# A change to a kernel

A Trainium2 kernel in raw Bass. Each change is traced through the code before it is run; then its result is given, and at the end why.

## The inputs

From the reference program:

~~~python
D_MODEL = 1024
BATCH = 1
SEQ = 256
DEPTH = 1
N_RET_HEADS = 8
RET_HEAD_DIM = D_MODEL // N_RET_HEADS
RET_WIDTH = N_RET_HEADS * RET_HEAD_DIM
RET_CHUNK = 128
ROPE_BASE = 10000.0
CONV_WIDTH = D_MODEL
CONV_GROUPS = 8
CONV_K = 3
FFN_HIDDEN = -(-8 * D_MODEL // (3 * 256)) * 256
EPS = 1e-6
N_MOD = 6
IN_SPLITS = [RET_WIDTH, RET_WIDTH, RET_WIDTH, RET_WIDTH,
             CONV_WIDTH, CONV_WIDTH, CONV_WIDTH,
             D_MODEL, D_MODEL]
IN_COLS = sum(IN_SPLITS)
DEPTH_2 = 2
CHUNK = 64
N_MIXERS = 2
N_RWKV = (DEPTH_2 + 1) // 2
N_MLSTM = DEPTH_2 // 2
NEG = -1e30
RW_HEAD = 64
RW_HEADS = D_MODEL // RW_HEAD
LORA_W = 64
LORA_A = 64
LORA_G = 160
RW_SEGS = (D_MODEL, LORA_W, D_MODEL, D_MODEL, LORA_A, LORA_G)
RW_IN = sum(RW_SEGS)
GN_EPS = 64e-5
ML_HEADS = 8
ML_QK = D_MODEL // 2 // ML_HEADS
ML_V = D_MODEL // ML_HEADS
ML_QKW = 2 * ML_HEADS * ML_QK
ML_VW = ML_HEADS * ML_V
ML_IN = ML_QKW + 2 * ML_VW + 2 * ML_HEADS
CONV_W = 4
GATE_CAP = 15.0
def setup_inputs(seed=0):
    out = dict(first_inputs(seed))
    for name, value in second_inputs(seed + 1).items():
        if name != "x":
            out[name + "_2"] = value
    return out
def setup_inputs(seed=0):
    import zlib
    import numpy as np
    out = dict(_drawn_inputs(seed))
    spreads = {}
    factors = {'ada_b': 3.178,
     'norm_mix_g': 8.0,
     'norm_ffn_g': 64.0,
     'final_norm_g': 2.8,
     'rw_w2_2': 8.0,
     'rw_a0_2': 8.0,
     'rw_k_k_2': 46.748,
     'rw_k_a_2': 23.237,
     'rw_gn_w_2': 31.853,
     'rw_gn_b_2': 64.0,
     'ml_conv_b_2': 8.0,
     'ml_b_i_2': 64.0,
     'ml_hn_w_2': 35.489,
     'ret_w_out': 4.312}
    for name, (base, spread) in spreads.items():
        noise = np.random.default_rng([zlib.crc32(name.encode()), seed]).standard_normal(out[name].shape)
        drawn = base * np.exp(spread * noise) if base else spread * noise
        out[name] = __import__('jax').numpy.asarray(drawn.astype(out[name].dtype))
    for name, factor in factors.items():
        out[name] = (out[name] * factor).astype(out[name].dtype)
    return out
~~~

## The kernel

This version passes the check below. Parts that the changes do not touch are left out, as marked.

~~~python
from contextlib import ExitStack
import concourse.bass as bass
import numpy as np
from concourse import mybir
F32 = mybir.dt.float32
F32R = mybir.dt.float32r
I32 = mybir.dt.int32
ALU = mybir.AluOpType
ACT = mybir.ActivationFunctionType
P = 128
D = 1024
T = 256
NF = D // P
PLANE = NF * T
FFN = 2816
NH = FFN // P
EPS = 1e-6
GN_EPS = 64e-5
KAPPA = float(np.exp(-0.5))
CH = 64
LEVELS = 5
CAP = 15.0
RING = 4
KT = 4
COLS = 512
SLOT = KT * COLS
NPLANES = 15
C_ID, C_ONE, C_BLK, C_MASK, C_LVL = 0, 128, 256, 384, 640
C_CAUS = C_LVL + 128 * (LEVELS + 1)
C_FREQ = C_CAUS + P
C_ZERO = C_FREQ + 2
NCONST = C_ZERO + 64
TWO_PI = (6.28125, 0.0019350051879882812, 3.019916050561733e-07)
VECS = [("c", 8), ("c_2", 8), ("ada_b", 48), ("ada_b_2", 96), ("norm_mix_g", 8), ("norm_ffn_g", 8),
# ... lines 35 to 37 left out
VOFF = {}
# ... lines 39 to 42 left out
NVEC = _n
# ... lines 44 to 69 left out
def build(nc, d):
    ctx = ExitStack()
    with ctx:
        def sb(name, shape, dt=F32):
            return ctx.enter_context(nc.sbuf_tensor(name, shape, dt))
        sems = {}
        def S(name):
            if name not in sems:
                sems[name] = ctx.enter_context(nc.semaphore(name))
            return sems[name]
# ... lines 80 to 82 left out
        X = sb("X", [P, NF, T])
# ... lines 84 to 87 left out
        nscale = sb("nscale", [P, NF])
# ... lines 89 to 95 left out
        for first, n in ((0, 1), (1, 1), (2, 1), (3, 1), (4, 1), (5, 1), (2, 3), (5, 3)):
            with ExitStack() as at_plane:
                if first:
                    at_plane.enter_context(nc.sbuf_tensor(f"below{first}_{n}", [P, first, PLANE], F32))
                parts_r[first, n] = at_plane.enter_context(nc.sbuf_tensor(f"parts{first}_{n}", [P, n, PLANE], F32R))
        arena = sb("arena", [P, NPLANES, PLANE])
        acc = [ctx.enter_context(nc.psum_tensor(f"acc{b}", [P, 1024], F32)) for b in range(2)]
        aux = [ctx.enter_context(nc.psum_tensor(f"aux{b}", [P, 512], F32)) for b in range(4)]
        def pl(i):
            return arena[:, i, :].rearrange("p (f t) -> p f t", t=T)
        def plr(i):
            return parts_r[i, 1][:, 0, :].rearrange("p (f t) -> p f t", t=T)
        def bcast(ap, n):
            return ap.rearrange("p (a t) -> p a t", a=1).to_broadcast([ap.shape[0], n, ap.shape[1]])
        def cc(o, n=P):
            return cst[:, o:o + n]
        def V(name, i=0, n=1, rows=P):
            return vec[0:rows, VOFF[name] + i:VOFF[name] + i + n]
# ... lines 114 to 116 left out
        def wait_filled(e, kind, name):
            a, n = (acc_jobs, 2) if kind == "acc" else (aux_jobs, 4)
            a = a[name]
            e.wait_ge(S(f"{kind}_filled{a % n}"), a // n + 1)
            return (acc if kind == "acc" else aux)[a % n]
        def drained(kind, name):
            a, n = (acc_jobs, 2) if kind == "acc" else (aux_jobs, 4)
            return S(f"{kind}_drained{a[name] % n}")
        def wait_drained(e, kind, name):
            a, n = (acc_jobs, 2) if kind == "acc" else (aux_jobs, 4)
            a = a[name]
            e.wait_ge(S(f"{kind}_drained{a % n}"), a // n + 1)
# ... lines 129 to 134 left out
        def add_slot(kind, dst, srcs):
            slots.append((kind, dst, srcs))
            return len(slots) - 1
        def landed(e, j):
            n = sum(len(slots[i][2]) for i in range(j % RING, j + 1, RING))
            e.wait_ge(S(f"w_landed{j % RING}"), 16 * n)
        def rows_of(w, k0, n, c0, ncols):
            return (P, 0, n, ncols, w[k0 * P:(k0 + n) * P, c0:c0 + ncols].rearrange("(k p) n -> p k n", p=P))
        def ada_half():
            g, half = len(ada_slots) // 2, len(ada_slots) % 2
            if g < 36:
                w = (d["ada_w"][0], d["ada_w_2"][0], d["ada_w_2"][1])[g // 12]
                ada_slots.append(add_slot("ada", None, [rows_of(w, KT * half, KT, (g % 12) * COLS, COLS)]))
        def ahead(name, n):
            j, n_split, n_ada = job_last[name], 0, 0
            while j + 1 < len(slots) and n_split < n:
                kind = slots[j + 1][0]
                if kind == "ada" and n_ada == 1:
                    break
                n_split += kind == "split"
                n_ada += kind == "ada"
                j += 1
            return j
        N_FIRST = 4
        def ada_sum(g):
            return arena[:, 10, COLS * g:COLS * (g + 1)] if g < N_FIRST else adaacc[:, :]
        A_IN, B_IN = (0, 1), (2, 3)
        HID_HI, HID_LO = 2, 5
        AR = arena[:, 4:6, :].rearrange("p a n -> p (a n)").rearrange("p (f g r t) -> p f g r t", f=NF, g=2, r=2)
        MM = arena[:, 11:15, :].rearrange("p a n -> p (a n)").rearrange("p (h q) -> p h q", q=512)
        TI = arena[:, 2, :].rearrange("p (h t) -> p h t", t=P)
        TT = arena[:, 3, :].rearrange("p (h t) -> p h t", t=P)
        NM = arena[:, 1, 0:1024].rearrange("p (b n) -> p b n", n=512)
        UU = arena[:, 1, 1024:2048].rearrange("p (b n) -> p b n", n=512)
        BTOK, KTOK = arena[:, 9, 0:1024], arena[:, 9, 1024:2048]
        XSA = arena[:, 2, 0:1024]
        SAT = arena[:, 2, 1024:2048]
# ... lines 172 to 183 left out
        def hid(base):
            return parts_r[base, 3][:, :, :].rearrange("p a n -> p (a n)")[:, 0:NH * T].rearrange(
                "p (f t) -> p f t", t=T)
        def tok(plane):
            return arena[:, plane, :].rearrange("p (g n) -> p g n", g=2)
        FW = [512] * 5 + [256]
        def level_steps(lv):
            steps = [("u", 0), ("u", 1), ("v", 0), ("u", 2), ("v", 1), ("t", 0), ("u", 3), ("v", 2), ("t", 1),
                     ("v", 3), ("t", 2), ("t", 3)]
            return [st for st in steps if lv < LEVELS or st[0] != "t"]
        @block.tensor
        def _(pe):
            n_used, n_hi_used, n_in, n_h = [0], [0], [0], [0]
            def begin(kind, name):
                jobs, n = (acc_jobs, 2) if kind == "acc" else (aux_jobs, 4)
                a = jobs[name] = len(jobs)
                if a >= n:
                    pe.wait_ge(S(f"{kind}_drained{a % n}"), a // n)
                return (acc if kind == "acc" else aux)[a % n], S(f"{kind}_filled{a % n}"), a // n + 1
            def mm(out, lhsT, rhs, start, stop):
                return pe.matmul(out, lhsT, rhs, start=start, stop=stop, skip_group_check=True)
            def ada_reduce(g):
                ps, filled, _ = begin("aux", f"ada{g}")
                pe.wait_ge(S("ada_summed"), g + 1)
                for m in range(4):
                    last = mm(ps[:, m:m + 1], ada_sum(g)[:, m * P:(m + 1) * P], ones[:, 0:1], m == 0, True)
                last.then_inc(filled, 1)
            def new_input(n=NF):
                base = n_in[0]
                n_in[0] += n
                return lambda k: pe.wait_ge(S("in_ready"), base + k + 1)
            def norm_input():
                base = n_h[0]
                n_h[0] += NF
                return (lambda k: pe.wait_ge(S("h_hi"), base + k + 1)), new_input()
# ... lines 219 to 232 left out
                def reduce_ready(before):
                    while 2 * len(streamed) + 1 < len(ada_slots) and ada_slots[2 * len(streamed) + 1] < before:
                        g = len(streamed)
                        streamed.append(g)
                        ada_reduce(g)
                        after_job[name].append(g)
# ... lines 239 to 242 left out
                        pe.wait_ge(S("w_hi"), q + 1)
                        w_h, w_l = whi[:, q % 2, :], wlo[:, q % 2, :]
                        if isinstance(ready, tuple):
                            parts = [(w_h, (x_hi,), ready[0]), (w_l, (x_hi,), None), (w_h, (x_lo,), ready[1])]
                        else:
                            parts = [(w_h, (x_hi, x_lo), ready), (w_l, (x_hi,), None)]
                    else:
                        landed(pe, j)
                        parts = [(ring[:, j % RING, :], (x_hi,), ready)]
                    for i, (wt, xs, wait) in enumerate(parts):
                        if i == 1:
                            if len(parts) == 2:
                                n_hi_used[0] += 1
                                last.then_inc(S("w_hi_used"), 1)
                                hi_used.append((S("w_hi_used"), n_hi_used[0]))
                            reduce_ready(j)
                            if before_end and k0 + n == nk:
                                before_end()
                            pe.wait_ge(S("w_split"), q + 1)
                        for i_m, (off, wd, m) in enumerate(tiles):
                            for k in range(n):
                                if wait and i_m == 0:
                                    wait(k0 + k)
                                rows = P if not srcs or k < len(srcs) - 1 else srcs[-1][0]
                                for x in xs:
                                    o = k * ncols + off
                                    last = mm(ps[0:wd, m * T:(m + 1) * T], wt[0:rows, o:o + wd],
                                              x[0:rows, k0 + k, :],
                                              k0 + k == 0 and i == 0 and x is xs[0] and m % 2 == 0,
                                              k0 + k == nk - 1 and i == len(parts) - 1)
                    if k0 + n < nk:
                        n_used[0] += 1
                        last.then_inc(S("w_used"), 1)
                        end = (S("w_used"), n_used[0])
                    else:
                        last.then_inc(filled, 1)
                        end = (filled, nth)
                    if x_lo is not None and len(parts) == 3:
                        hi_used.append(end)
                    if x_lo is not None:
                        used.append(end)
                    else:
                        freed[j] = end
                job_last[name] = max(j for _, _, j in todo)
                reduce_ready(job_last[name])
                if reuse is None:
                    ada_half()
                return todo[-1][2]
            def norm(i, fs=range(NF)):
                if fs[0] == 0:
                    norm_ps[0] = begin("aux", f"norm{i}")[0:2]
                ps, filled = norm_ps[0]
                for f in fs:
                    pe.wait_ge(S("sq_ready"), NF * i + f + 1)
                    last = mm(ps[:, 0:T], ones, pl(14)[:, f, :], f == 0, f == NF - 1)
                if fs[-1] == NF - 1:
                    last.then_inc(filled, 1)
            norm_ps = [None]
            first_half, second_half = range(NF // 2), range(NF // 2, NF)
            def sums(name, sem, lhsT, plane, j):
                ps, filled, _ = begin("aux", f"{name}{j}")
                pe.wait_ge(S(sem), j + 1)
                mm(ps[:, :], lhsT, arena[:, plane, 512 * j:512 * (j + 1)], True, True).then_inc(filled, 1)
            def to_tokens(name, plane, g, b, waits):
                ps, filled, _ = begin("aux", f"{name}{g}{b}")
                waits()
                for m in range(4):
                    last = pe.matmul(ps[:, m * P:(m + 1) * P], pl(plane)[:, 4 * b + m, g * P:(g + 1) * P], ident,
                                     is_transpose=True, start=m == 0, stop=True, skip_group_check=True)
                last.then_inc(filled, 1)
            def ffn(l, wg, cg, wu, cu, wd, next_norm):
                x = (plr(0), plr(1))
                r = norm_input()
                for c, n in enumerate(FW):
                    stream(f"fg{l}{c}", wg, cg + COLS * c, n, NF, *x, ready=r if c == 0 else None)
                    stream(f"fu{l}{c}", wu, cu + COLS * c, n, NF, *x)
                r = new_input(NH)
                for c in range(2):
                    stream(f"fd{l}{c}", wd, COLS * c, COLS, NH, hid(HID_HI), hid(HID_LO), ready=r if c == 0 else None,
                           before_end=(lambda: norm(next_norm, first_half)) if c == 1 else None)
                norm(next_norm, second_half)
            def pair(name, w, c0, planes, ready=None, next_norm=None):
                for c in range(2):
                    stream(f"{name}{c}", w, c0 + COLS * c, COLS, NF, plr(planes[0]), plr(planes[1]),
                           ready=ready if c == 0 else None,
                           before_end=(lambda: norm(next_norm, first_half)) if next_norm and c == 1 else None)
                if next_norm:
                    norm(next_norm, second_half)
            for half in range(2 * N_FIRST):
                ada_half()
            pe.wait_ge(S("cst_in"), 16)
            for g in range(N_FIRST):
                if g == N_FIRST - 1:
                    norm(0)
                streamed.append(g)
                ada_reduce(g)
            w_in = d["w_in"][0]
            pair("q", w_in, 0, A_IN, norm_input())
            pe.wait_ge(S("cst_in"), 32)
            pair("k", w_in, D, A_IN)
            pair("v", w_in, 2 * D, A_IN)
            pair("g", w_in, 3 * D, A_IN)
            for g in range(2):
                for b in range(2):
                    to_tokens("vt", 4, g, b, lambda: wait_drained(pe, "acc", f"v{b}"))
            pair("b", w_in, 4 * D, A_IN)
            def ret_scores(h):
                ps, filled, _ = begin("aux", f"rs{h}")
                pe.wait_ge(S("roped"), 2)
                mm(ps[:, 0:T], pl(3)[:, h, 0:P], pl(2)[:, h, :], True, True)
                mm(ps[:, T:T + P], pl(3)[:, h, P:T], pl(2)[:, h, P:T], False, True).then_inc(filled, 1)
            def weighted(name, h, w, vplane, sem, n, den):
                ps, filled, _ = begin("aux", f"{name}{h}")
                pe.wait_ge(S(sem), n)
                last = mm(ps[:, 0:T], tok(vplane)[:, 0, h * P:(h + 1) * P], w[:, 0:T], True, False)
                last = mm(ps[:, P:T], tok(vplane)[:, 1, h * P:(h + 1) * P], w[:, T:T + P], False, True)
                if den:
                    last = mm(ps[:, T:2 * T], ones, w[:, 0:T], False, False)
                    last = mm(ps[:, T + P:2 * T], ones, w[:, T:T + P], False, True)
                last.then_inc(filled, 1)
            def ret_y(h):
                if h == 0:
                    for g in range(2):
                        for b in range(2):
                            wait_drained(pe, "aux", f"vt{g}{b}")
                weighted("ry", h, pbuf[:, h % 2, :], 5, "ret_w", h + 1, False)
            ret_scores(0)
            ret_scores(1)
            for n, (c0, nm) in enumerate([(5, "c"), (6, "u")]):
                for c in range(2):
                    stream(f"{nm}{c}", w_in, c0 * D + COLS * c, COLS, NF, plr(0), plr(1))
                    h = 2 * (2 * n + c)
                    ret_y(h)
                    ret_y(h + 1)
                    if h + 2 < NF:
                        ret_scores(h + 2)
                        ret_scores(h + 3)
            stream("ga0", w_in, 7 * D, COLS, NF, plr(0), plr(1))
            for h in range(NF):
                wait_drained(pe, "aux", f"ry{h}")
            for j in range(4):
                sums("rmean", "ry_all", ones, 13, j)
            stream("ga1", w_in, 7 * D + COLS, COLS, NF, plr(0), plr(1))
            for j in range(4):
                sums("rvar", "ret_sq", ones, 14, j)
            pair("gb", w_in, 8 * D, A_IN)
            pair("co", d["conv_w_out"][0], 0, B_IN, new_input())
            pair("ro", d["ret_w_out"][0], 0, A_IN, new_input())
            pair("mo", d["mix_w_out"][0], 0, B_IN, new_input(), 1)
            ffn(0, d["ffn_w_gate"][0], 0, d["ffn_w_up"][0], 0, d["ffn_w_down"][0], 2)
            norm(3)
            w_in = d["rw_w_in_2"][0]
            def small(name, w, c0, ncols, x, ready, tiles):
                stream(name, w, c0, ncols, NF, x, None, ready=ready, tiles=tiles)
            small("wl", w_in, D, 64, pl(0), new_input(), [(0, 64, 0)])
            small("al", w_in, 3 * D + 64, 64, pl(1), new_input(), [(0, 64, 0)])
            four = lambda c: [(c * COLS + m * P, P, m) for m in range(4)]
            for nm, src, w, x in (("w2", "wl", d["rw_w2_2"][0], lora[:, 0:1, :]),
                                  ("a2", "al", d["rw_a2_2"][0], lora[:, 1:2, :]),
                                  ("g2", "gl", d["rw_g2_2"][0], lora[:, 2:4, :])):
                if nm == "g2":
                    pair("r", w_in, 0, (0, 1), new_input())
                    pair("kk", w_in, D + 64, (4, 5), new_input())
                    small("gl", w_in, 3 * D + 128, 160, pl(14), new_input(), [(0, P, 0), (P, 32, 1)])
                    for j in range(4):
                        sums("kkn", "kk_sq", blk, 3, j)
                wait_drained(pe, "acc", src)
                if nm == "g2":
                    srcs = [(P, 0, 1, D, w[0:P, :].rearrange("(k p) n -> p k n", k=1)),
                            (32, D, 1, D, w[P:P + 32, :].rearrange("(k p) n -> p k n", k=1))]
                    nk = 2
                else:
                    srcs = [(64, 0, 1, D, w.rearrange("(k p) n -> p k n", k=1))]
                    nk = 1
                j = stream(nm + "0", w, 0, D, nk, x, None, tiles=four(0), srcs=srcs)
                stream(nm + "1", w, 0, D, nk, x, None, tiles=four(1), srcs=srcs, reuse=j)
            for j in range(4):
                sums("bon", "rk_ready", blk, 11, j)
            pair("vv", w_in, 2 * D + 64, (0, 1), new_input())
            for g in range(2):
                for b in range(2):
                    to_tokens("wt", 11, g, b, lambda: wait_drained(pe, "acc", f"vv{b}"))
            rows = [slice(0, 64), slice(64, 128)]
            bh, kh = pl(7), pl(10)
            for g in range(2):
# ... lines 428 to 537 left out
            def ml_num(h):
                if h == 0:
                    for g in range(2):
                        for b in range(2):
                            wait_drained(pe, "aux", f"mt{g}{b}")
                weighted("nd", h, dbuf[:, 3 + h % 2, :], 6, "ml_w", h + 1, True)
# ... lines 544 to 561 left out
        def _(act):
            count = {}
            def do(ins, sig="act_step"):
                count[sig] = count.get(sig, 0) + 1
                last[0] = sig
                ins.then_inc(S(sig), 1)
            last = [None]
            def fence(sig=None):
                act.wait_ge(S(sig or last[0]), count[sig or last[0]])
            f_ = act.activation
            split_at = [0]
            def pump(upto):
                while split_at[0] < len(split_of) and split_of[split_at[0]] <= upto:
                    q = split_at[0]
                    j = split_of[q]
                    _, _, srcs = slots[j]
                    n = sum(s[2] * s[3] for s in srcs)
                    landed(act, j)
                    if q >= 2:
                        act.wait_ge(*hi_used[q - 2])
                        act.wait_ge(S("w_split"), q - 1)
                    f_(whi[:, q % 2, 0:n], ring[:, j % RING, 0:n], ACT.Copy).then_inc(S("w_hi"), 1)
                    split_at[0] += 1
            def job(name):
                pump(ahead(name, 2))
            def drain(kind, name, out, in_, func, last=True, **kw):
                ins = f_(out, in_, func, **kw)
                if last:
                    ins.then_inc(drained(kind, name), 1)
                else:
                    do(ins)
            def drain4(name, plane, c, func):
                job(name)
                ps = wait_filled(act, "acc", name)
                drain("acc", name, arena[:, plane, 1024 * c:1024 * (c + 1)], ps[:, :], func)
            def squares(i, fs):
                if fs[0] == NF // 2 or len(fs) == NF:
                    load_table(ACT.Sqrt)
                for f in fs:
                    if i:
                        act.wait_ge(S("x_ready"), NF * (i - 1) + f + 1)
                    do(f_(pl(14)[:, f, :], X[:, f, :], ACT.Square), "sq_ready")
            def last_pair(name, i):
                job(f"{name}0")
                squares(i, range(NF // 2))
                job(f"{name}1")
                squares(i, range(NF // 2, NF))
            def norm(i):
                ps = wait_filled(act, "aux", f"norm{i}")
                drain("aux", f"norm{i}", rs[:, :], ps[:, 0:T], ACT.Sqrt, scale=1.0 / D, bias=EPS)
            scaled = [0]
            def shift(l, which, val, planes, sig="h_hi"):
                for f in range(NF):
                    act.wait_ge(S("h_scaled"), NF * scaled[0] + f + 1)
                    out = plr(planes[0])[:, f, :] if planes else pl(val)[:, f, :]
                    do(f_(out, pl(val)[:, f, :], ACT.Identity,
                          bias=mods[:, l, 24 * which + f:24 * which + f + 1]), sig)
                scaled[0] += 1
            def load_table(func):
                do(f_(tiny[:, :], cst[:, C_ONE:C_ONE + 1], func))
            def head_inverse(name, plane, scale, eps):
                for j in range(4):
                    ps = wait_filled(act, "aux", f"{name}{j}")
                    drain("aux", f"{name}{j}", arena[:, plane, 512 * j:512 * (j + 1)], ps[:, :], ACT.Ln,
                          scale=scale, bias=eps)
                for j in range(4):
                    act.wait_ge(drained("aux", f"{name}{j}"), aux_jobs[f"{name}{j}"] // 4 + 1)
                    quarter = arena[:, plane, 512 * j:512 * (j + 1)]
                    do(f_(quarter, quarter, ACT.Exp, scale=-0.5), "head_inv")
            def ffn(l, i):
                for c, n in enumerate(FW):
                    job(f"fg{l}{c}")
                    ps = wait_filled(act, "acc", f"fg{l}{c}")
                    if c >= 2:
                        act.wait_ge(S("prod_ready"), len(FW) * l + c - 1)
                    drain("acc", f"fg{l}{c}", silug[:, c % 2, 0:n // P, :].rearrange("p m t -> p (m t)"),
                          ps[:, 0:2 * n], ACT.Silu)
                    job(f"fu{l}{c}")
                last_pair(f"fd{l}", i)
            act.dma_start(posi, d["positions"].partition_broadcast(P)).then_inc(S("pos_in"), 16)
# ... lines 642 to 658 left out
            def tokens(name, g, b, dst):
                ps = wait_filled(act, "aux", f"{name}{g}{b}")
                drain("aux", f"{name}{g}{b}", dst[:, 512 * b:512 * (b + 1)], ps[:, :], ACT.Copy)
            def ret_drain(h):
                ps = wait_filled(act, "aux", f"ry{h}")
                drain("aux", f"ry{h}", pl(13)[:, h, :], ps[:, 0:T], ACT.Copy)
            for n in range(4):
                if n < 2:
                    drain4(f"c{n}", 8, n, ACT.Copy)
                else:
                    job(f"u{n - 2}")
                ret_drain(2 * n)
                ret_drain(2 * n + 1)
# ... lines 672 to 677 left out
            head_inverse("rvar", 14, 1.0 / P, EPS)
            drain4("gb0", 10, 0, ACT.Sigmoid)
            drain4("gb1", 10, 1, ACT.Sigmoid)
            for nm in ("co", "ro"):
                for c in range(2):
                    job(f"{nm}{c}")
            last_pair("mo", 1)
            norm(1)
# ... lines 686 to 691 left out
            for nm, rws, b, func in (("wl", 64, 0, ACT.Tanh), ("al", 64, 1, ACT.Copy)):
                job(nm)
                ps = wait_filled(act, "acc", nm)
                drain("acc", nm, lora[0:rws, b, :], ps[0:rws, 0:T], func)
            for nm, bias, plane in (("w2", "rw_w0_2", 6), ("a2", "rw_a0_2", 7)):
                for c in range(2):
                    job(f"{nm}{c}")
                    ps = wait_filled(act, "acc", f"{nm}{c}")
                    for m in range(4):
# ... lines 701 to 705 left out
            for j in range(4):
                act.wait_ge(S("kk_raw"), 2 * j + 2)
                do(f_(arena[:, 3, 512 * j:512 * (j + 1)], arena[:, 2, 512 * j:512 * (j + 1)], ACT.Square), "kk_sq")
            job("gl")
            ps = wait_filled(act, "acc", "gl")
            do(f_(lora[:, 2, :], ps[:, 0:T], ACT.Sigmoid))
# ... lines 712 to 734 left out
            def turn(name, g, b):
                ps = wait_filled(act, "aux", name)
                drain("aux", name, TI[:, 4 * b:4 * b + 4, :].rearrange("p h t -> p (h t)"), ps[:, :], ACT.Copy)
# ... lines 738 to 775 left out
            for c in range(2):
                drain4(f"qk{c}", 2, c, ACT.Copy)
            job("gt")
            act.wait_ge(S("gate_b"), 1)
            ps = wait_filled(act, "acc", "gt")
# ... lines 781 to 832 left out
        def _(dve):
            count = {}
            def do(ins, sig="dve_step"):
                count[sig] = count.get(sig, 0) + 1
                last[0] = sig
                ins.then_inc(S(sig), 1)
                return count[sig]
            last = [None]
            def fence(sig=None):
                dve.wait_ge(S(sig or last[0]), count[sig or last[0]])
            tt, ts, stt = dve.tensor_tensor, dve.tensor_scalar, dve.scalar_tensor_tensor
            cp = dve.tensor_copy
            at = [0]
            n_split, n_ada = [0], [0]
            def pump(upto):
                while at[0] <= min(upto, len(slots) - 1):
                    j = at[0]
                    kind, _, srcs = slots[j]
                    if kind == "split":
                        q = n_split[0]
                        n = sum(s[2] * s[3] for s in srcs)
                        dve.wait_ge(S("w_hi"), q + 1)
                        if q >= 2:
                            dve.wait_ge(*used[q - 2])
                        tt(wlo[:, q % 2, 0:n], ring[:, j % RING, 0:n], whi[:, q % 2, 0:n].bitcast(F32),
                           ALU.subtract).then_inc(S("w_split"), 1)
                        freed[j] = (S("w_split"), q + 1)
                        n_split[0] += 1
                    elif kind == "ada":
                        g, half = n_ada[0] // 2, n_ada[0] % 2
                        cs = silu_c[:, (0 if g < 12 else 8) + KT * half:][:, 0:KT]
                        if g == 0 and half == 0:
                            dve.wait_ge(S("c_ready"), 1)
                        landed(dve, j)
                        if half == 0 and g > N_FIRST:
                            wait_filled(dve, "aux", f"ada{g - 1}")
                        for k in range(KT):
                            w = ring[:, j % RING, k * COLS:(k + 1) * COLS]
                            if half == 0 and k == 0:
                                last_ada[0] = (S("dve_step"), do(ts(ada_sum(g), w, cs[:, 0:1], None, ALU.mult)))
                                continue
                            dve.wait_ge(*last_ada[0])
                            sig = "dve_step" if k < KT - 1 else ("ada_half", "ada_summed")[half]
                            n = do(stt(out=ada_sum(g), in0=w, scalar=cs[:, k:k + 1], in1=ada_sum(g),
                                       op0=ALU.mult, op1=ALU.add), sig)
                            last_ada[0] = (S(sig), n)
                        freed[j] = last_ada[0]
                        n_ada[0] += 1
                    at[0] += 1
            last_ada = [None]
            def ada_finish(g):
                ps = wait_filled(dve, "aux", f"ada{g}")
                l, c = g // 12, 4 * (g % 12)
                b = V("ada_b", c, 4) if l == 0 else V("ada_b_2", 48 * (l - 1) + c, 4)
                tt(mods[:, l, c:c + 4], ps[:, 0:4], b, ALU.add).then_inc(drained("aux", f"ada{g}"), 1)
                ada_done[0] = g
            ada_done = [-1]
            def job(name):
                pump(ahead(name, 1))
            def done(name):
                for g in after_job[name]:
                    ada_finish(g)
                pump(ahead(name, 2))
            def mod(l, i, f=0, n=1):
                g = 12 * l + (8 * i + f + n - 1) // 4
                assert g <= ada_done[0], (l, i, g, ada_done[0])
                return mods[:, l, 8 * i + f:8 * i + f + n]
            def mods_ready(l, i):
                g = 12 * l + (8 * i + 7) // 4
                assert g <= ada_done[0]
                wait_drained(dve, "aux", f"ada{g}")
            def to_input(planes, val, f, nhid=None, sig="in_ready"):
                hi, lo = planes
                n = do(cp(hi, val))
                dve.wait_ge(S("dve_step"), n)
                do(tt(lo, val, hi.bitcast(F32), ALU.subtract), sig)
            def plane_input(planes, plane, fs=range(NF)):
                hi, lo, val = plr(planes[0]), plr(planes[1]), pl(plane)
                n = do(cp(hi[:, fs[0], :], val[:, fs[0], :]))
                for f in fs:
                    m = n
                    if f != fs[-1]:
                        n = do(cp(hi[:, f + 1, :], val[:, f + 1, :]))
                    dve.wait_ge(S("dve_step"), m)
                    do(tt(lo[:, f, :], val[:, f, :], hi[:, f, :].bitcast(F32), ALU.subtract), "in_ready")
                fence()
            def norm_scale(i):
                wait_drained(dve, "aux", f"norm{i}")
                do(dve.reciprocal(rs[:, :], rs[:, :]))
                fence()
            def norm_mod(i, l, which, gain, val, planes, sig="in_ready"):
                mods_ready(l, 3 * which + 1)
                sc, sh = mod(l, 3 * which + 1, 0, NF), 3 * which
                if gain:
                    do(stt(out=nscale[:, :], in0=sc, scalar=1.0, in1=V(gain, 0, NF), op0=ALU.add, op1=ALU.mult))
                else:
                    do(ts(nscale[:, :], sc, 1.0, None, ALU.add))
                norm_scale(i)
                for f in range(NF):
                    do(stt(out=pl(val)[:, f, :], in0=X[:, f, :], scalar=nscale[:, f:f + 1], in1=rs[:, :],
                           op0=ALU.mult, op1=ALU.mult), "h_scaled")
                if planes:
                    for f in range(NF):
                        dve.wait_ge(S("h_hi"), norm_mods[0] * NF + f + 1)
                        do(stt(out=plr(planes[1])[:, f, :], in0=pl(val)[:, f, :], scalar=mod(l, sh, f),
                               in1=plr(planes[0])[:, f, :].bitcast(F32), op0=ALU.add, op1=ALU.subtract), "in_ready")
                    norm_mods[0] += 1
                pump(later[0])
            norm_mods, later = [0], [-1]
            def head_center(name, plane, n, sig):
                for j in range(4):
                    ps = wait_filled(dve, "aux", f"{name}mean{j}")
                    y = arena[:, plane, 512 * j:512 * (j + 1)]
                    stt(out=y, in0=ps[:, :], scalar=-1.0 / n, in1=y, op0=ALU.mult, op1=ALU.add)\
                        .then_inc(drained("aux", f"{name}mean{j}"), 1)
            n_head_inv = [0]
            def head_inv_ready():
                n_head_inv[0] += 1
                dve.wait_ge(S("head_inv"), n_head_inv[0])
            def head_scale(plane, sqp):
                for j in range(4):
                    sl = slice(512 * j, 512 * (j + 1))
                    head_inv_ready()
                    do(tt(arena[:, plane, sl], arena[:, plane, sl], arena[:, sqp, sl], ALU.mult))
            def update_x(name, l, i):
                for c in range(2):
                    job(f"{name}{c}")
                    ps = wait_filled(dve, "acc", f"{name}{c}")
                    for m in range(4):
                        f = 4 * c + m
                        do(stt(out=X[:, f, :], in0=ps[:, m * T:(m + 1) * T], scalar=mod(l, i, f), in1=X[:, f, :],
                               op0=ALU.mult, op1=ALU.add), "x_ready")
                    dve_drained(f"{name}{c}")
                    if c == 0:
                        done(f"{name}{c}")
                for g in after_job[f"{name}1"]:
                    ada_finish(g)
                later[0] = ahead(f"{name}1", 2)
            def dve_drained(name):
                dve.wait_ge(S("x_ready"), count["x_ready"])
                dve.sem_inc(drained("acc", name), 1)
            def ffn(l, ml, mw):
                for c, n in enumerate(FW):
                    job(f"fg{l}{c}")
                    done(f"fg{l}{c}")
                    job(f"fu{l}{c}")
                    wait_drained(dve, "acc", f"fg{l}{c}")
                    ps = wait_filled(dve, "acc", f"fu{l}{c}")
                    pr = prod[:, c % 2, 0:n // P, :]
                    tt(pr.rearrange("p m t -> p (m t)"), ps[:, 0:2 * n],
                       silug[:, c % 2, 0:n // P, :].rearrange("p m t -> p (m t)"), ALU.mult)\
                        .then_inc(drained("acc", f"fu{l}{c}"), 1)
                    wait_drained(dve, "acc", f"fu{l}{c}")
                    o = slice(4 * c, 4 * c + n // P)
                    k = do(cp(hid(HID_HI)[:, o, :], pr), "prod_ready")
                    dve.wait_ge(S("prod_ready"), k)
                    for m in range(n // P):
                        do(tt(hid(HID_LO)[:, 4 * c + m, :], pr[:, m, :],
                              hid(HID_HI)[:, 4 * c + m, :].bitcast(F32), ALU.subtract), "in_ready")
                    done(f"fu{l}{c}")
                update_x(f"fd{l}", ml, mw)
            def skip(names):
                for n in names:
                    job(n)
                    done(n)
            pump(2 * N_FIRST - 3)
            for g in range(N_FIRST - 1):
                ada_finish(g)
            pump(2 * N_FIRST - 1)
            ada_finish(N_FIRST - 1)
            norm_mod(0, 0, 0, "norm_mix_g", 13, A_IN)
            pump(9)
            dve.wait_ge(S("pos_in"), 16)
            dve.wait_ge(S("cst_in"), 32)
            scr = pl(9)
            do(cp(scr[:, 0, :], posi))
            fence()
            do(ts(scr[:, 0, :], scr[:, 0, :], cc(C_FREQ, 1), None, ALU.mult))
            fence()
            for dst, quarter in ((sinb, 0.0), (cosb, 0.25)):
                n = scr[:, 1, :]
                do(ts(n, scr[:, 0, :], float(1 / (2 * np.pi)), quarter, ALU.mult, ALU.add))
                fence()
                do(ts(n, n, 12582912.0, None, ALU.add))
                fence()
                do(ts(n, n, 12582912.0, None, ALU.subtract))
                fence()
                src = scr[:, 0, :]
                for part in TWO_PI:
                    do(stt(out=dst, in0=n, scalar=-part, in1=src, op0=ALU.mult, op1=ALU.add))
                    fence()
                    src = dst
                if quarter:
                    do(ts(dst, dst, float(np.pi / 2), None, ALU.add))
                    fence()
                do(ts(dst, dst, 3.1415925, -3.1415925, ALU.min, ALU.max), "angles")
            dve.wait_ge(S("trig"), 2)
            do(ts(sinb, sinb, cc(C_FREQ + 1, 1), None, ALU.mult))
            fence()
            def rope(plane, nm):
                for c in range(2):
                    wait_drained(dve, "acc", f"{nm}{c}")
                t, tmp = pl(plane), pl(14)
                for a, b in ((slice(0, 64), slice(64, 128)), (slice(64, 128), slice(0, 64))):
                    do(tt(tmp[a, :, :], t[b, :, :], bcast(sinb[b, :], NF), ALU.mult))
                fence()
                do(tt(t, t, bcast(cosb, NF), ALU.mult))
                fence()
                do(tt(t, t, tmp, ALU.add), "roped")
                fence("roped")
            skip(["q0", "q1", "k0"])
            rope(2, "q")
            skip(["k1", "v0"])
            rope(3, "k")
            skip(["v1", "g0", "g1"])
            for g in range(2):
                for b in range(2):
                    ps = wait_filled(dve, "aux", f"vt{g}{b}")
                    cp(tok(5)[:, g, 512 * b:512 * (b + 1)], ps[:, :]).then_inc(drained("aux", f"vt{g}{b}"), 1)
            skip(["b0", "b1"])
            def ret_weights(h):
                ps = wait_filled(dve, "aux", f"rs{h}")
                if h >= 2:
                    wait_filled(dve, "aux", f"ry{h - 2}")
                tt(pbuf[:, h % 2, :], ps[:, 0:384], dec[:, h, :], ALU.mult).then_inc(drained("aux", f"rs{h}"), 1)
                wait_drained(dve, "aux", f"rs{h}")
                dve.sem_inc(S("ret_w"), 1)
            dve.wait_ge(S("dec_in"), 16)
            ret_weights(0)
            ret_weights(1)
            for n in range(4):
                nm = f"c{n}" if n < 2 else f"u{n - 2}"
                job(nm)
                if n >= 2:
                    c = n - 2
                    ps = wait_filled(dve, "acc", nm)
                    wait_drained(dve, "acc", f"c{c}")
                    o = arena[:, 8, 1024 * c:1024 * (c + 1)]
                    tt(o, ps[:, :], o, ALU.mult).then_inc(drained("acc", nm), 1)
                done(nm)
                if n < 3:
                    ret_weights(2 * n + 2)
                    ret_weights(2 * n + 3)
            job("ga0")
            done("ga0")
            for h in range(NF):
                wait_drained(dve, "aux", f"ry{h}")
            dve.sem_inc(S("ry_all"), 4)
            head_center("r", 13, P, "ret_c")
            for j in range(4):
                wait_drained(dve, "aux", f"rmean{j}")
                dve.sem_inc(S("ret_c"), 1)
            job("ga1")
            done("ga1")
            for c in range(2):
                wait_drained(dve, "acc", f"u{c}")
                wait_drained(dve, "acc", f"b{c}")
            u, cv = pl(8), pl(5)
            for f in range(NF):
                do(ts(cv[:, f, :], u[:, f, :], V("conv_w", 16 + f), None, ALU.mult))
                fence()
                for tap, back in ((1, 1), (0, 2)):
                    do(stt(out=cv[:, f, back:T], in0=u[:, f, 0:T - back], scalar=V("conv_w", 8 * tap + f),
                           in1=cv[:, f, back:T], op0=ALU.mult, op1=ALU.add))
                    fence()
                do(tt(pl(7)[:, f, :], pl(7)[:, f, :], cv[:, f, :], ALU.mult))
                fence()
                to_input((plr(2)[:, f, :], plr(3)[:, f, :]), pl(7)[:, f, :], f)
            job("gb0")
            done("gb0")
            head_scale(13, 14)
            fence()
            do(tt(arena[:, 6, :], arena[:, 6, :], arena[:, 13, :], ALU.mult))
            fence()
            job("gb1")
            done("gb1")
            wait_filled(dve, "acc", "gb1")
            plane_input(A_IN, 6)
            for c in range(2):
                job(f"co{c}")
                wait_drained(dve, "acc", f"gb{c}")
                ps = wait_filled(dve, "acc", f"co{c}")
                tt(arena[:, 8, 1024 * c:1024 * (c + 1)], ps[:, :], arena[:, 10, 1024 * c:1024 * (c + 1)], ALU.mult)\
                    .then_inc(drained("acc", f"co{c}"), 1)
                done(f"co{c}")
            for c in range(2):
                job(f"ro{c}")
                ps = wait_filled(dve, "acc", f"ro{c}")
                o = arena[:, 9, 1024 * c:1024 * (c + 1)]
                tt(o, ps[:, :], o, ALU.mult).then_inc(drained("acc", f"ro{c}"), 1)
                wait_drained(dve, "acc", f"ro{c}")
                wait_drained(dve, "acc", f"co{c}")
                do(tt(o, o, arena[:, 8, 1024 * c:1024 * (c + 1)], ALU.add))
                fence()
                plane_input(B_IN, 9, range(4 * c, 4 * c + 4))
                done(f"ro{c}")
            update_x("mo", 0, 2)
            norm_mod(1, 0, 1, "norm_ffn_g", 13, A_IN)
            ffn(0, 0, 5)
            norm_scale(2)
            for f in range(NF):
                do(stt(out=X[:, f, :], in0=X[:, f, :], scalar=V("final_norm_g", f), in1=rs[:, :], op0=ALU.mult,
                       op1=ALU.mult), "x_ready")
            norm_mod(3, 1, 0, None, 2, None)
            dve.wait_ge(S("h_whole"), NF)
            hf, xx = pl(2), pl(3)
            do(tt(xx[:, :, 1:T], hf[:, :, 0:T - 1], hf[:, :, 1:T], ALU.subtract))
            do(ts(xx[:, :, 0:1], hf[:, :, 0:1], -1.0, None, ALU.mult))
            fence()
            def mixed(i, plane, sig="in_ready"):
                for f in range(NF):
                    do(stt(out=pl(plane)[:, f, :], in0=xx[:, f, :], scalar=V("rw_mix_2", 8 * i + f), in1=hf[:, f, :],
                           op0=ALU.mult, op1=ALU.add), sig)
            mixed(1, 0)
            mixed(4, 1)
            mixed(0, 13, "dve_step")
            fence()
            skip(["wl", "al"])
            wait_filled(dve, "acc", "al")
            plane_input((0, 1), 13)
            mixed(2, 13, "dve_step")
            fence()
            skip(["w20", "w21"])
            plane_input((4, 5), 13)
            mixed(5, 14)
            mixed(3, 13, "dve_step")
            skip(["a20", "a21"])
            for c in range(2):
                wait_drained(dve, "acc", f"w2{c}")
            ld, cum = pl(6), pl(12)
            for f in range(NF):
                for n in range(4):
                    sl = slice(64 * n, 64 * n + 64)
                    do(dve.tensor_tensor_scan(cum[:, f, sl], ld[:, f, sl], cst[:, C_ZERO:C_ZERO + 64], 0.0,
                                              ALU.add, ALU.add))
                if f == 3:
                    skip(["r0"])
            skip(["r1"])
            wait_filled(dve, "acc", "r1")
            plane_input((0, 1), 13)
            dve.sem_inc(S("cum_ready"), 1)
            skip(["kk0", "kk1"])
            for c in range(2):
                wait_drained(dve, "acc", f"kk{c}")
                wait_drained(dve, "acc", f"a2{c}")
                wait_drained(dve, "acc", f"r{c}")
            for f in range(NF):
                do(ts(pl(2)[:, f, :], pl(10)[:, f, :], V("rw_k_k_2", f), None, ALU.mult), "kk_raw")
            job("gl")
            for f in range(NF):
                do(ts(pl(11)[:, f, :], pl(7)[:, f, :], 1.0, V("rw_k_a_2", f), ALU.subtract, ALU.mult))
            fence()
            do(stt(out=arena[:, 10, :], in0=arena[:, 11, :], scalar=1.0, in1=arena[:, 10, :], op0=ALU.add,
                   op1=ALU.mult))
            fence()
            for f in range(NF):
                do(stt(out=pl(11)[:, f, :], in0=pl(9)[:, f, :], scalar=V("rw_r_k_2", f), in1=pl(10)[:, f, :],
                       op0=ALU.mult, op1=ALU.mult))
            fence()
            dve.sem_inc(S("rk_ready"), 4)
            done("gl")
            for j in range(4):
                ps = wait_filled(dve, "aux", f"kkn{j}")
# ... lines 1196 to 1201 left out
            for g in range(2):
                gs = slice(g * P, (g + 1) * P)
                do(tt(AR[:, :, g, 1, :], pl(9)[:, :, gs], pl(14)[:, :, gs], ALU.mult), "hats")
            job("g20")
            dve.wait_ge(S("decays"), 2)
            do(tt(arena[:, 10, :], arena[:, 10, :], arena[:, 13, :], ALU.mult), "hats")
            do(tt(arena[:, 7, :], arena[:, 7, :], arena[:, 13, :], ALU.mult))
            done("g20")
            for j in range(4):
                sl = slice(512 * j, 512 * (j + 1))
# ... lines 1212 to 1217 left out
            do(stt(out=arena[:, 7, :], in0=arena[:, 7, :], scalar=-1.0, in1=arena[:, 2, :], op0=ALU.mult,
                   op1=ALU.mult), "hats")
            job("vv0")
            for g in range(2):
                a_hat = AR[:, :, g, 0, :]
                kkn, em = pl(2)[:, :, g * P:(g + 1) * P], pl(14)[:, :, g * P:(g + 1) * P]
                do(cp(a_hat[:, :, 0::64], kkn[:, :, 0::64]), "hats")
                for c in range(2):
                    do(tt(a_hat[:, :, 64 * c + 1:64 * c + 64], kkn[:, :, 64 * c + 1:64 * c + 64],
                          em[:, :, 64 * c:64 * c + 63], ALU.mult), "hats" if c else "dve_step")
            done("vv0")
            skip(["vv1"])
            for c in range(2):
# ... lines 1231 to 1318 left out
            G = lambda i: gts[:, i, :]
# ... lines 1320 to 1386 left out
            ffn(2, 2, 5)
            norm_scale(7)
            for f in range(NF):
                do(stt(out=pl(0)[:, f, :], in0=X[:, f, :], scalar=V("final_w_2", f), in1=rs[:, :], op0=ALU.mult,
                       op1=ALU.mult), "y_out")
        @block.sync
        def _(sp):
            sp.dma_start(vec[:, :], d["vec"]).then_inc(S("vec_in"), 16)
            for j, (kind, _, srcs) in enumerate(slots):
                if j == 1:
                    sp.dma_start(cst[:, 0:C_BLK], d["cst"][:, 0:C_BLK]).then_inc(S("cst_in"), 16)
                if j == 2 * N_FIRST - 4:
                    sp.dma_start(X[:, :, :], d["x"]).then_inc(S("x_in"), 16)
                if j == 2 * N_FIRST + 3:
                    sp.dma_start(cst[:, C_BLK:], d["cst"][:, C_BLK:]).then_inc(S("cst_in"), 16)
                if j >= RING:
# ... lines 1403 to 1410 left out
_VEC_NAMES = [n for n, _ in VECS]
_BIG = ["positions", "ada_w", "w_in", "ret_w_out", "conv_w_out", "mix_w_out", "ffn_w_gate", "ffn_w_up", "ffn_w_down",
        "ada_w_2", "rw_w_in_2", "rw_w2_2", "rw_a2_2", "rw_g2_2", "rw_w_out_2", "ml_w_in_2", "ml_b_i_2", "ml_b_f_2",
        "ml_w_out_2", "ffn_w_gu_2", "ffn_w_down_2"]
def kernel(**inputs):
# ... lines 1416 to 1424 left out
    for n, a in arrays.items():
        d[n] = nc.dram_tensor(f"in_{n}", a.shape, mybir.dt.from_np(a.dtype), kind="ExternalInput").ap()
    d["out"] = nc.dram_tensor("out_y", (P, NF, T), F32, kind="ExternalOutput").ap()
# ... lines 1428 to 1432 left out
~~~

## The check

Each version is built for the chip and then run in the instruction-level simulator with its race detector on. The run must end, and the outputs must be finite and agree with the reference within bounds. A version can fail by a data race, a semaphore race, a deadlock, NaN or inf, wrong values, a read of memory that it has not written, or a refusal by the build. The simulator fills memory that was never written with NaN and refuses most reads of bytes that still belong to an earlier tile.

## Change 1, to the kernel above

~~~diff
--- before.py
+++ after.py
@@ -332,7 +332,7 @@
                 ada_half()
             pe.wait_ge(S("cst_in"), 16)
             for g in range(N_FIRST):
-                if g == N_FIRST - 1:
+                if g == N_FIRST - 2:
                     norm(0)
                 streamed.append(g)
                 ada_reduce(g)
@@ -927,7 +927,8 @@
                     do(stt(out=nscale[:, :], in0=sc, scalar=1.0, in1=V(gain, 0, NF), op0=ALU.add, op1=ALU.mult))
                 else:
                     do(ts(nscale[:, :], sc, 1.0, None, ALU.add))
-                norm_scale(i)
+                if i > 0:
+                    norm_scale(i)
                 for f in range(NF):
                     do(stt(out=pl(val)[:, f, :], in0=X[:, f, :], scalar=nscale[:, f:f + 1], in1=rs[:, :],
                            op0=ALU.mult, op1=ALU.mult), "h_scaled")
@@ -996,10 +997,12 @@
                     job(n)
                     done(n)
             pump(2 * N_FIRST - 3)
-            for g in range(N_FIRST - 1):
+            for g in range(N_FIRST - 2):
                 ada_finish(g)
+            norm_scale(0)
             pump(2 * N_FIRST - 1)
-            ada_finish(N_FIRST - 1)
+            for g in range(N_FIRST - 2, N_FIRST):
+                ada_finish(g)
             norm_mod(0, 0, 0, "norm_mix_g", 13, A_IN)
             pump(9)
             dve.wait_ge(S("pos_in"), 16)
~~~

### Trace

1. Hunks in order.
 - PE loop: `norm(0)` moves from before `ada_reduce(3)` to before `ada_reduce(2)`. This changes aux job numbers, hence banks and the `aux_filled*`/`aux_drained*` counts.
 - `norm_mod`: `norm_scale(i)` runs only for i > 0. This touches `rs`, `nscale` and the `dve_step` waits.
 - DVE start: `ada_finish` 0 and 1, then `norm_scale(0)`, then `pump(7)`, then `ada_finish` 2 and 3.

2. Aux numbering. `begin` numbers jobs in PE order. Before: ada0=0, ada1=1, ada2=2, norm0=3, ada3=4. After: ada0=0, ada1=1, norm0=2, ada2=3, ada3=4. The readers look names up in `aux_jobs`, so ACT's `norm(0)` waits `aux_filled2` >= 1 and signals `aux_drained2`. ada2 uses bank 3. ada3 is still job 4 in bank 0 and waits `aux_drained0` >= 1, which comes from `ada_finish(0)`. No stale name or count remains.

3. Can the early `norm_scale(0)` hang? DVE waits `aux_drained2` >= 1 before `pump(7)`. That needs ACT's norm drain, PE's norm matmuls, `sq_ready` 1 to 8, and X.
 - The X DMA is issued at j == 4, ahead of slot 4's own `if j >= RING` branch. Slots 0 to 3 need no freed slot.
 - PE reaches `norm(0)` after ada_reduce(0) and (1), which need `ada_summed` 1 and 2. `pump(5)` computes slots 0 to 5, so `ada_summed` reaches 3.
 - The ACT startup lines are partly left out. Were ACT to pump splits before its norm, it could do only q = 0 and 1, slots 8 and 9. q = 2 waits `hi_used[0]`, which comes from PE work behind `h_hi`. Slots 8 and 9 need slots 4 and 5 freed, and `pump(5)` frees both. No cycle shows.

4. Then `pump(7)` sums g = 3 and gives `ada_summed` 4. PE's `ada_reduce(2)` needs 3 and `ada_reduce(3)` needs 4, so both fill. `ada_finish(2)` and `(3)` meet their fills. `ada_done` ends at 3, and `mods_ready(0, 1)` asks g = (8+7)//4 = 3, so the assert holds.

5. `rs`: the reciprocal follows `wait_drained(dve, "aux", "norm0")`, and `norm_scale` ends with `fence()`. The later reads of `rs` in `norm_mod` are ordered by that fence. The next ACT write of `rs` is `norm(1)`, far behind. This access is closed.

6. `mods`: columns 8 to 11 come from `ada_finish(2)`, columns 12 to 15 from `ada_finish(3)`. `mods_ready` waits only `aux_drained0` >= 2, from the ada3 add. The ada2 add is older in the same DVE queue, which the Trainium skill's TensorE page calls strict FIFO. The later add's completion therefore stands for the earlier one, and no finding is drawn here.

7. What else did the removed call do inside `norm_mod(0, ...)`? Formerly the order was `do(stt(out=nscale[:, :], ...))`, then the reciprocal by `do`, then `fence()`. Both `do` calls signal `dve_step`, so the fence waited for a count that included the `nscale` write. That fence was the only wait between writing and reading `nscale`.

8. After the change, at i = 0 with gain "norm_mix_g", the issue order is:
 - `wait_drained` for ada3, before the write;
 - `do(stt(out=nscale[:, :], ...))`, incrementing `dve_step`;
 - `do(stt(out=pl(val)[:, 0, :], ..., scalar=nscale[:, 0:1], in1=rs[:, :]))`, signalling `h_scaled`.
 Does any wait lie between? `if i > 0` skips the only candidate, and the f loop has no `wait_ge`. The fence from the early `norm_scale(0)` precedes the `nscale` write and cannot cover it.

9. Does the same queue order it? The Trainium skill's VectorE page says the DRAIN does not make a same-engine read-after-write safe: a `[P,1]` result used as the next op's per-partition scalar was read stale in every trial without a semaphore. Here `nscale[:, 0:1]` is exactly that scalar operand, so nothing orders the two accesses. f = 0 reads straight behind the writer; f = 1 to 7 read with no wait either.

10. Other trips: norm_mod with i = 1 and i = 3 still calls `norm_scale` and keeps its fence. Only the first call is exposed.

11. Weighing: buffer counts, bank reuse and progress hold. The unfenced `nscale` write followed by its read as a scalar is present on every schedule, early in the run. With the race detector on, it should be reported before stale values (NaN from unwritten bytes, or wrong numbers) are judged at an output. The forecast is a data race on `nscale`.

Verdict before the run: it fails with a data race (chance of passing: 4 in 100).

### Result

The version failed with a data race.

~~~text
RaceCondition: Single-core race (core 0)
READ(nscale) without proper synchronization with prior op WRITE(nscale) which is DVE instruction #38, but this READ is only synchronized with DVE instructions through #37.
Prior Instruction I-13105 : DVE TensorScalarPtr wait:S[aux_drained0]>=2 out=[dt.float32@nscale_set:[[8, 128], [1, 8]]] in=[dt.float32@mods_set+8:[[144, 128], [1, 8]], 1, dt.float32@vec_set+160:[[368, 128], [1, 8]]] op0=AluOpType.add reverse0=False op1=AluOpType.mult reverse1=False apply_transpose=False is_tensor_scalar_addr=False is_scalar_tensor_tensor=True is_tensor_tensor_scan=False negate_second_output=False  update:S[dve_step]++1
Current Instruction I-13106 : DVE TensorScalarPtr out=[dt.float32@arena_set+26624:[[30720, 128], [1, 256]]] in=[dt.float32@X_set:[[2048, 128], [1, 256]], dt.float32@nscale_set:[[8, 128], [1, 1]], dt.float32@rs_set:[[256, 128], [1, 256]]] op0=AluOpType.mult reverse0=False op1=AluOpType.mult reverse1=False apply_transpose=False is_tensor_scalar_addr=False is_scalar_tensor_tensor=True is_tensor_tensor_scan=False negate_second_output=False  update:S[h_scaled]++1
~~~

## Trying a fix

Steps 7 to 9 found this fault. I-13105, DVE instruction #38, writes `nscale`; I-13106 reads it as its scalar, ordered only through #37. The printed wait, `aux_drained0` >= 2, belongs to the writer. A `dve_step` fence after the write is needed on the i = 0 path.

~~~diff
--- before.py
+++ after.py
@@ -930,4 +930,6 @@
                 if i > 0:
                     norm_scale(i)
+                else:
+                    fence()
                 for f in range(NF):
                     do(stt(out=pl(val)[:, f, :], in0=X[:, f, :], scalar=nscale[:, f:f + 1], in1=rs[:, :],
~~~

Both `nscale` branches signal `dve_step` through `do`, so `fence()` waits for the write itself before the f loop reads it. It waits on completed DVE work only and adds no increment, so no count moves and no cycle arises. The early reciprocal stays, with its own fence for `rs`. What remains is a hidden fault from the moved `norm(0)` and its new bank, in the unprinted ACT startup; the printed counts give none. Chance of passing: 93 in 100.

The patched version passed the check.

The pass confirms that the added `fence()` orders the `nscale` write before its reads in the simulator; the patched version was not run on a chip. It cures the fault: at i = 0 it waits for the write's own `dve_step` count. The early `norm_scale(0)` and the moved `norm(0)` both stay, so no part of the change is given up. Waiting on the count that `do` returns, as `to_input` does, would serve too.

## Why change 1 failed

The rule is the Trainium skill's VectorE page: the DRAIN does not make a same-engine read-after-write safe. Before the change, the `fence()` that ends `norm_scale` protected these lines. One of the page's measured stale cases is a `[P,1]` scalar operand written by `tensor_reduce`; f = 0 reads that operand kind, so a chip would likely be harmed (not run). One intervening DVE op removed the staleness there, so f = 1 to 7 are less exposed.

The trace in hindsight. The forecast was right, and by the true cause; steps 7 to 9 decided it. Step 7 is false in "That fence was the only wait between writing and reading `nscale`": `norm_scale` also issued `wait_drained(dve, "aux", f"norm{i}")` there. Two waits stood between; only the fence counted the writer's `dve_step`. Step 9 widened the page's `tensor_reduce` measurement to "a `[P,1]` result" and left out that one intervening op removed it.

Step 3 leaned on left-out ACT startup lines. The patched version keeps the same early order and passed, which settles its hang question for the simulator. Step 6's order of the ada2 and ada3 adds drew no complaint: the checker counts everything through #37 as synchronized.

To carry over. When a helper call is moved or guarded away, list what its closing fence covered besides its own result, and check that every write just before the old place, here a per-partition scalar on VectorE, still has a wait before its first read.
